# A change to a kernel

A Trainium2 kernel in raw Bass. Each change is traced through the code before it is run; then its result is given, and at the end why.

## The inputs

From the reference program:

~~~python
D_MODEL = 2048
BATCH = 1
SEQ = 256
DEPTH = 2
GRID_W = 64
HEAD_DIM = 128
A_HEADS = 8
A_KV_HEADS = 2
B_HEADS = 4
B_Q_LORA = 512
B_KV_LORA = 256
B_NOPE = 128
B_ROPE = 64
B_V = 128
C_HEADS = 4
WIN_ROWS = 8
WIN_COLS = 16
D_MIX = A_HEADS * HEAD_DIM + B_HEADS * B_V + C_HEADS * HEAD_DIM
Q_BLOCK = 128
ROPE_THETA = 10000.0
NORM_EPS = 1e-6
IN_SPLITS = (
    A_HEADS * HEAD_DIM,
    A_KV_HEADS * HEAD_DIM,
    A_KV_HEADS * HEAD_DIM,
    A_HEADS * HEAD_DIM,
    B_Q_LORA,
    B_KV_LORA,
    B_ROPE,
    B_HEADS * B_V,
    C_HEADS * HEAD_DIM,
    C_HEADS * HEAD_DIM,
    C_HEADS * HEAD_DIM,
    C_HEADS * HEAD_DIM,
)
D_IN = sum(IN_SPLITS)
DEPTH_2 = 1
MIX_WIDTH = D_MODEL
NSA_HEAD_DIM = 64
NSA_HEADS = (MIX_WIDTH // 2) // NSA_HEAD_DIM
NSA_KV_HEADS = max(1, NSA_HEADS // 4)
NSA_GROUP = NSA_HEADS // NSA_KV_HEADS
NSA_WIDTH = NSA_HEADS * NSA_HEAD_DIM
NSA_KV_WIDTH = NSA_KV_HEADS * NSA_HEAD_DIM
CMP_LEN = 32
CMP_STRIDE = 16
CMP_HIDDEN = 128
EPS = 1e-6
def setup_inputs(seed=0):
    out = dict(first_inputs(seed))
    for name, value in second_inputs(seed + 1).items():
        if name != "x":
            out[name + "_2"] = value
    return out
def setup_inputs(seed=0):
    import zlib
    import numpy as np
    out = dict(_drawn_inputs(seed))
    spreads = {}
    factors = {'b_q_norm': 2.673,
     'b_ada_2': 7.85,
     'g_norm_mix_2': 8.0,
     'g_norm_ffn_2': 26.553,
     'g_norm_final_2': 8.058,
     'cmp_pe_k_2': 8.0,
     'cmp_pe_v_2': 43.693,
     'cmp_k_w1_2': 3.299,
     'cmp_k_w2_2': 3.147,
     'g_nsa_out_2': 64.0,
     'g_ret_out_2': 8.0,
     'peer_u_2': 2.669}
    for name, (base, spread) in spreads.items():
        noise = np.random.default_rng([zlib.crc32(name.encode()), seed]).standard_normal(out[name].shape)
        drawn = base * np.exp(spread * noise) if base else spread * noise
        out[name] = __import__('jax').numpy.asarray(drawn.astype(out[name].dtype))
    for name, factor in factors.items():
        out[name] = (out[name] * factor).astype(out[name].dtype)
    return out
~~~

## The kernel

This version passes the check below. Parts that the changes do not touch are left out, as marked.

~~~python
from contextlib import ExitStack
import numpy as np
import concourse.bass as bass
from concourse import mybir
P = 128
F32 = mybir.dt.float32
F32R = mybir.dt.float32r
F16 = mybir.dt.float16
U32 = mybir.dt.uint32
ALU = mybir.AluOpType
ACT = mybir.ActivationFunctionType
AX = mybir.AxisListType.X
SEQ, DM = 256, 2048
T = SEQ // P
KD = DM // P
LAYERS = 2
# ... lines 17 to 20 left out
NSA_HEADS, NSA_D = 16, 64
# ... lines 22 to 27 left out
R = 4
UNIT = 2048
# ... lines 30 to 37 left out
G_EXP = G_WQ + WQ_G
PARTS = 4
PART = KEYS // PARTS
PART_G = PART // R
EXPERT_ORDER = ("U0", "U1", "V0", "U2", "V1", "U3", "V2", "V3")
G_OF = {name: G_EXP + i * PART_G for i, name in enumerate(EXPERT_ORDER)}
HALVED = "V2"
PASS_G = PART_G // 2
# ... lines 46 to 102 left out
class Steps:
    def __init__(self, eng, sem):
        self.eng, self.sem, self.base, self.n = eng, sem, 0, 0
    def region(self, base):
        self.base, self.n = base, 0
    def __call__(self, ins):
        ins.then_inc(self.sem, 1)
        self.n += 1
    def done(self):
        self.eng.wait_ge(self.sem, self.base + self.n)
# ... lines 113 to 120 left out
def block(nc, stream, ada, cond, small, const1, const2, decays, keys, nbr_bias, g_post, g_final, x, out):
    ctx = ExitStack()
    def sb(name, shape, dt=F32):
        return ctx.enter_context(nc.sbuf_tensor(name, shape, dt))
    def sem(name):
        return ctx.enter_context(nc.semaphore(name))
    with ctx:
        X = sb("X", [P, T, DM])
        ring = sb("ring", [P, R, UNIT])
# ... lines 130 to 137 left out
        pairs = []
        with ExitStack() as before_stage:
            pairs.append(before_stage.enter_context(nc.sbuf_tensor("pairs0", [P, 2, 2, SEQ], F32R)))
        stage_h, stage_l = sb("stage_h", [P, 2, SEQ], F32R), sb("stage_l", [P, 2, SEQ], F32R)
# ... lines 142 to 149 left out
        with ExitStack() as before_hh:
            pairs.append(before_hh.enter_context(nc.sbuf_tensor("pairs1", [P, 2, 2, SEQ], F32R)))
        hhl = sb("hhl", [P, KD, 2, SEQ], F32R)
        hh, hl = hhl[:, :, 0, :], hhl[:, :, 1, :]
        wh, wl = sb("wh", [P, 2, UNIT], F32R), sb("wl", [P, 2, UNIT], F32R)
        act_e = [sb("act0", [P, PART, SEQ]), sb("act1", [P, PART, SEQ])]
        ps = ctx.enter_context(nc.psum_tensor("ps", [P, 8, 512], F32))
# ... lines 157 to 190 left out
        gpost = area(ACTS + 6144 + KD * SEQ, DM)
# ... lines 192 to 204 left out
        decay3 = [area(256 + DM, 4, 3 * P), area(WL + 1536, 4, 3 * P)]
# ... lines 206 to 209 left out
        cmp_in = [area(256 + DM, 4, CMP_LEN, NCMP), area(HH + 4096, 4, CMP_LEN, NCMP)]
# ... lines 211 to 218 left out
        flat = [act_e[i][:, :, :].rearrange("p a b -> p (a b)") for i in range(2)]
# ... lines 220 to 238 left out
        gate2row = side
        gfin = area(0, DM, buf=flat[0])
        ysum = [area(4096, T, DM, buf=flat[i]) for i in range(2)]
        ysum2 = area(HH + KD * SEQ, T, DM // 2)
        squares = area(0, T, DM, buf=flat[1])
# ... lines 244 to 255 left out
        grow = area(ACTS + 6144 + KD * SEQ, DM)
# ... lines 257 to 265 left out
        x_done, x_half, xg_done, grow_done = sem("x_done"), sem("x_half"), sem("xg_done"), sem("grow_done")
# ... lines 267 to 291 left out
        rss_done, rrs_done, r_normed = sem("rss_done"), sem("rrs_done"), sem("r_normed")
        r_ready = sem("r_ready")
        nss_done, nrs_done, n_normed, ot_full, ot_done = (sem("nss_done"), sem("nrs_done"), sem("n_normed"),
                                                          sem("ot_full"), sem("ot_done"))
        g1_full = sem("g1_full")
        sc_full, sc_done, sc_done2, routed, rexp_in, rexp_done = sem("sc_full"), sem("sc_done"), sem("sc_done2"), sem("routed"), sem("rexp_in"), sem("rexp_done")
# ... lines 298 to 309 stand in the diff
        TM_N = TM_G + WO_G
        N_TM2 = LAYERS * TM_N
        N_WO2 = N_TM2 + TM2_G
        N_FM = LAYERS * FM_G * R
        N_WQ = N_FM + FM2_G * R
        N_U = N_WQ + WQ_G * R
# ... lines 316 to 318 left out
        def _(sp):
            sp.dma_start(ring[:, 0, :], stream[0]).then_inc(w_ready[0], 16)
            sp.dma_start(SM[:, :], small).then_inc(loaded, 16)
            sp.dma_start(X[:, :, :], x.rearrange("b (t p) d -> p (b t) d", p=P)).then_inc(loaded, 16)
            sp.dma_start(crow, cond.rearrange("p (a b) -> p a b", a=2)).then_inc(cond_ready, 16)
            for s in range(1, R):
                sp.dma_start(ring[:, s, :], stream[s]).then_inc(w_ready[s], 16)
            with sp.Fori(1, GROUPS) as g:
                for s in range(R):
                    sp.wait_ge(lo_done, g * R + (s + 1 - R))
                    sp.dma_start(ring[:, s, :], stream[g * R + s]).then_inc(w_ready[s], 16)
            sp.wait_ge(unit_done, G_OF["V3"] * R)
            sp.dma_start(gfin, g_final).then_inc(gfin_ready, 16)
            for t in range(T):
                sp.wait_ge(fin_ready, t + 1)
                sp.dma_start(out[0, t * P:(t + 1) * P, :], X[:, t, :]).then_inc(out_done, 16)
            sp.wait_ge(out_done, 16 * T)
        @blk.tensor
        def _(pe):
# ... lines 338 to 345 left out
            def split(g, c):
                pe.wait_ge(lo_done, g * R + (c + 1))
# ... lines 348 to 353 left out
            def rows_group(g, n, pair, cols=512, use=None, layer=None, after_first=None, place=(0, 1, 2, 3)):
                pe.wait_ge(tm_free, n + 1)
                for s in range(R):
                    if use is not None:
                        operand_part(use, s)
                    if layer is not None:
                        norm_part(layer, s)
                    split(g, s)
                    for t in range(T):
                        tok = slice(t * P, (t + 1) * P)
                        for kk in range(4):
                            w, k = slice(kk * 512, kk * 512 + cols), 4 * place[s] + kk
                            first, end = s == 0 and kk == 0, s == R - 1 and kk == 3
                            o = ps[:, 2 * pair + t, 0:cols]
                            mm(o, hh[:, k, tok], wh[:, s % 2, w], start=first, stop=False)
                            mm(o, hh[:, k, tok], wl[:, s % 2, w], start=False, stop=False)
                            last = mm(o, hl[:, k, tok], wh[:, s % 2, w], start=False, stop=end)
                    last.then_inc(unit_done, 1)
                    if after_first is not None and s == 0:
                        after_first()
            def up(g, c, n, use=None, halves=None):
                pe.wait_ge(fm_free, n + 1)
                if halves is None:
                    split(g, c)
                else:
                    pe.wait_ge(lo_half, halves)
                for k in range(KD):
                    if halves is not None and k == KD // 2:
                        split(g, c)
                        settle()
                    if use is not None and k % 4 == 0:
                        operand_part(use, k // 4)
                    w = slice(k * P, (k + 1) * P)
                    mm(ps[:, 4 + c, :], wh[:, c % 2, w], hhl[:, k, :, :].rearrange("p a b -> p (a b)"), start=(k == 0), stop=False,
                       skip_group_check=True)
                    last = mm(ps[:, 4 + c, 0:SEQ], wl[:, c % 2, w], hh[:, k, :], start=False, stop=(k == KD - 1),
                              skip_group_check=True)
                last.then_inc(unit_done, 1)
# ... lines 392 to 402 left out
            with pe.Fori(0, LAYERS) as l:
# ... lines 404 to 406 left out
                for p, cols in ((0, 512), (1, TM_END)):
                    rows_group(l * LAYER_G + (TM_G - 2 + p), l * TM_N + (TM_G - 2 + p), p, cols)
                with pe.Fori(0, FM_G) as i:
                    for c in range(R):
                        up(l * LAYER_G + i + TM_G, c, l * FM_C + i * R + c)
                pe.wait_ge(qk_ready, 2 * (l + 1))
                pe.wait_ge(fm_free, (l + 1) * FM_C + R)
                for b in range(5):
                    for half in range(2):
                        for t in range(T):
                            at = (2 * b + half) * HD
# ... lines 418 to 564 left out
            def nscores(i):
                g, br = i // 2, i % 2
                for r in range(4):
                    c, half = nsa_chunk(4 * g + r)
# ... lines 569 to 594 left out
            for i in range(8):
# ... lines 596 to 606 left out
                elif i == 6:
# ... lines 608 to 675 left out
            def batch(n, b, bank):
                pe.wait_ge(hot_done, n + 1)
                for j in range(BATCH):
                    at = (j % 4) * TOKEN_COLS
                    last = mm(ps[:, bank + j // 4, at:at + GATE_PARTS * PART], hot1[:, b, j, :],
                              hot2[:, b, :, j, :], start=True, stop=True)
                last.then_inc(g_full, 1)
# ... lines 683 to 694 stand in the diff
                            up(i + g0, c, i * R + (n0 + c))
                        else:
                            up(i + g0, c, i * R + (n0 + c), halves=i * R + c)
            def down(g, c, first, last_unit):
                split(g, c)
                for t in range(T):
                    tok = slice(t * P, (t + 1) * P)
                    passes = [(stage_h, wh), (stage_h, wl), (stage_l, wh)]
                    for j, (lhs, rhs) in enumerate(passes):
                        for d in range(4):
                            last = mm(ps[:, 4 * t + d, :], lhs[:, c % 2, tok], rhs[:, c % 2, d * 512:(d + 1) * 512],
                                      start=first and j == 0, stop=last_unit and j == 2, skip_group_check=True)
                last.then_inc(unit_done, 1)
            def down_quarter(q):
# ... lines 709 to 715 stand in the diff
                with pe.Fori(g0 + 1, g0 + PART_G - 1) as g:
                    for c in range(R):
                        down(g, c, False, False)
                for c in range(R):
                    down(g0 + PART_G - 1, c, False, c == R - 1)
            def down_half_unit(g, c, p, first, last_unit):
                split(g, c)
                for i2 in range(2):
                    for t in range(T):
                        tok = slice(t * P, (t + 1) * P)
                        for j, (part, rhs) in enumerate(((0, wh), (0, wl), (1, wh))):
                            for d in range(2):
                                at = i2 * (DM // 2) + d * 512
                                last = mm(ps[:, 4 * t + 2 * p + d, :], pairs[c % 2][:, part, i2, tok], rhs[:, c % 2, at:at + 512],
                                          start=first and i2 == 0 and j == 0, stop=last_unit and i2 == 1 and j == 2,
                                          skip_group_check=True)
                last.then_inc(unit_done, 1)
            def down_halves(q):
                pe.wait_ge(g_used, (q + 1) * PART)
                pe.wait_ge(fm_free, N_U + PARTS * PART + R)
                for p in range(2):
# ... lines 737 to 743 stand in the diff
                            down_half_unit(i + g0, c, p, first and c == 0, end and c == R - 1)
                    slots(0, True, False)
                    with pe.Fori(1, PASS_G - 1) as i:
                        slots(i, False, False)
                    slots(PASS_G - 1, False, True)
            for j in range(WQ_G * R):
                up(G_WQ + j // R, j % R, N_WQ + j, use=None if j else LAYERS + 2)
# ... lines 751 to 761 left out
            for c in range(R):
                j = PART - R + c
                if c == 2:
                    pe.wait_ge(g2_done, 1)
# ... lines 766 to 770 left out
                up(G_OF["U0"] + PART_G - 1, c, N_U + j, halves=j)
# ... lines 772 to 777 left out
            down_quarter(PARTS - 1)
        @blk.scalar
        def _(act):
            def f(o, i, func, **kw):
                return nc.scalar.activation(o, i, func, **kw)
            def square_sums(i):
                act.wait_ge(x_done, T * i + 1)
                f(Xn[:, 0, :], X[:, 0, :], ACT.Square, accum_out=ss2[:, 0:1]).then_inc(sq_done, 1)
                for half in range(2):
                    act.wait_ge(x_half if half == 0 else x_done, i + 1 if half == 0 else T * i + 2)
                    cols = slice(half * (DM // 2), (half + 1) * (DM // 2))
                    f(Xn[:, 1, cols], X[:, 1, cols], ACT.Square, accum_out=xs[:, half:half + 1]).then_inc(sq_done, 1)
            def prenorm(i, use, scale, shift, first=0):
                for part in range(4):
# ... lines 792 to 799 left out
                    f(hh[:, 4 * part:4 * part + 4, :], hT[:, 4 * part:4 * part + 4, :], ACT.Copy).then_inc(hh_done, 1)
            def quarters(src):
                return [src[:, 4 * part:4 * part + 4, :] for part in range(4)]
            def high_operand(parts):
                for part in range(4):
                    f(hh[:, 4 * part:4 * part + 4, :], parts[part], ACT.Copy).then_inc(hh_done, 1)
            def high(g, c, free=False, cols=512):
                act.wait_ge(w_ready[c], 16 * (g + 1))
                if not free:
                    act.wait_ge(unit_done, g * R + (c - 1))
                return f(blocks(wh[:, c % 2, :], cols), blocks(ring[:, c, :], cols), ACT.Copy)
            def next_high_halves(g, c):
                g, c = g + (c + 1) // R, (c + 1) % R
                act.wait_ge(unit_done, g * R + (c - 1))
                for half, signal in ((0, hi_half), (1, hi_done)):
                    cols = slice(half * (UNIT // 2), (half + 1) * (UNIT // 2))
                    if half == 0:
                        act.wait_ge(w_ready[c], 16 * (g + 1))
                    f(wh[:, c % 2, cols], ring[:, c, cols], ACT.Copy).then_inc(signal, 1)
            def next_high(g, c, free=False, cols=512):
                high(g + (c + 1) // R, (c + 1) % R, free, cols).then_inc(hi_done, 1)
            def rows_slots(dst, g, col, pair, free=False, cols=512, after=512):
                for c in range(R):
                    next_high(g, c, free and c == 0, cols if c < R - 1 else after)
                rows_out(dst, g, col, pair, cols)
            def rows_out(dst, g, col, pair, cols=512):
                act.wait_ge(unit_done, g * R + R)
                f(dst[:, :, bass.ds(col, cols)], ps[:, 2 * pair:2 * pair + 2, 0:cols], ACT.Copy).then_inc(tm_free, 1)
            def half_out(dst, g, c, chunk):
                act.wait_ge(unit_done, g * R + (c + 1))
                f(dst[:, chunk, :], ps[:, 4 + c, SEQ:2 * SEQ], ACT.Copy).then_inc(half_done, 1)
# ... lines 831 to 834 left out
            high(0, 0, True).then_inc(hi_done, 1)
# ... lines 836 to 838 left out
            with act.Fori(0, LAYERS) as l:
                square_sums(l)
                for b in range(8):
# ... lines 842 to 844 left out
                    for k in (2 * b, 2 * b + 1):
                        ins = f(hh[:, k, :], ps[:, b, (k % 2) * SEQ:(k % 2 + 1) * SEQ], ACT.Copy, scale=gcol[:, k:k + 1])
                    ins.then_inc(nh_done, 1)
# ... lines 848 to 863 left out
                for b in range(0, 5, 2):
                    act.wait_ge(tr_full, 8 * l + (b + 1))
                    f(qkT[:, 2 * b:2 * b + 2, :], ps[:, b, :], ACT.Copy).then_inc(tr_done, 1)
# ... lines 867 to 881 left out
                f(qnT, ps[:, 4:6, :], ACT.Copy).then_inc(lat_done, 1)
                act.wait_ge(unit_done, gl * R + 3)
                f(knT, ps[:, 4:6, :], ACT.Copy).then_inc(lat_done, 1)
                act.wait_ge(unit_done, gl * R + 4)
                f(vB, ps[:, 6:8, :], ACT.Copy).then_inc(lat_done, 1)
                act.sem_inc(hi_done, R)
                gw0 = l * LAYER_G + (TM_G + FM_G + LAT_G)
                def high_heads(part):
                    at = 4 * PLACE[part]
                    f(hh[:, at:at + 4, :], OT[:, 4 * part:4 * part + 4, :], ACT.Copy).then_inc(hh_done, 1)
                for j in range(ROUNDS):
                    if j < ROUNDS - 2:
                        act.wait_ge(t_full, ROUNDS * l + (j + 1))
                        f(probT[j % 2], ps[:, 4:6, :], ACT.Copy).then_inc(pt_done, 1)
                        exps(j + 2)
                    if j == 2:
                        high(gw0, 0).then_inc(hi_done, 1)
# ... lines 899 to 906 left out
                f(probT[1], ps[:, 4:6, :], ACT.Copy).then_inc(pt_done, 1)
# ... lines 908 to 957 left out
            act.sem_inc(hi_done, R)
# ... lines 959 to 978 left out
            for i in range(8):
                act.wait_ge(n_t, i + 1)
                f(nprobT_flat[:, 0:8 * P], ps[:, 4:6, :], ACT.Copy).then_inc(n_pt, 1)
# ... lines 982 to 993 left out
            def nsa_chunks(first):
                for c in range(first, first + 4):
                    act.wait_ge(ot_full, c // 2 + 1)
                    f(OT2[0][:, c, :], ps[:, 2 + (c // 2) % 2, (c % 2) * SEQ:(c % 2 + 1) * SEQ], ACT.Copy,
                      scale=c2("g_nsa")[:, c:c + 1]).then_inc(ot_done, 1)
            def high_part(part, src):
                f(hh[:, 4 * part:4 * part + 4, :], src, ACT.Copy).then_inc(hh_done, 1)
            act.wait_ge(n_full, 8)
            high(G_WO2, 0).then_inc(hi_done, 1)
# ... lines 1003 to 1019 left out
            for i in range(WO_G):
                for c in range(R):
                    if i or c > 1:
                        next_high(G_WO2 + i, c)
                    if i == 1 and c == 0:
                        act.wait_ge(g1_full, 1)
                        act.wait_ge(hl_done, (LAYERS + 2) * 4)
                        f(grow.rearrange("p (a b) -> p a b", a=4), ps[:, 4:8, :], ACT.Copy).then_inc(grow_done, 1)
                    if i and c >= R - T:
                        t = c - (R - T)
                        act.wait_ge(xg_done, i)
                        f(lsquares[:, t, 0:512], X[:, t, (i - 1) * 512:i * 512], ACT.Square,
# ... lines 1032 to 1034 left out
            act.wait_ge(x_done, T * (LAYERS + 2))
            for t in range(T):
                f(Xn[:, t, (WO_G - 1) * 512:DM], X[:, t, (WO_G - 1) * 512:DM], ACT.Square,
# ... lines 1038 to 1040 left out
            def high_v(g, c, q):
                high(g, c)
                chunk = (g - G_OF[f"V{q}"]) * R + c
                f(stage_h[:, c % 2, :], act_e[q % 2][:, chunk, :], ACT.Copy).then_inc(hi_done, 1)
            def high_pair(g, c, chunk):
                high(g, c)
                f(pairs[c % 2][:, 0, :, :], act_e[0][:, bass.ds(chunk, 2), :], ACT.Copy).then_inc(hi_done, 1)
            def down_halves(q):
                for p in range(2):
                    g0 = G_OF[HALVED] + p * PASS_G
                    with act.Fori(0, PASS_G - 1) as i:
                        for c in range(R):
                            high_pair(i + (g0 + (c + 1) // R), (c + 1) % R, i * (2 * R) + 2 * (c + 1))
                    for c in range(R - 1):
                        high_pair(g0 + PASS_G - 1, c + 1, PART - 2 * R + 2 * (c + 1))
                    if p == 0:
                        high_pair(g0 + PASS_G, 0, 0)
                    else:
                        high(G_OF["V3"], 0)
                        act.wait_ge(g_used, PARTS * PART)
                        f(stage_h[:, 0, :], act_e[1][:, 0, :], ACT.Copy).then_inc(hi_done, 1)
                        act.wait_ge(x_done, T * (LAYERS + 5))
                    act.wait_ge(unit_done, (g0 + PASS_G) * R)
                    f(ysum2[:, 0, :], ps[:, 2 * p:2 * p + 2, :], ACT.Copy).then_inc(y_used, 1)
            def down_slots(g, q):
                for c in range(R):
                    high_v(g + (c + 1) // R, (c + 1) % R, q)
            def up_quarter(q):
# ... lines 1069 to 1075 stand in the diff
                        for c in range(R):
                            if c < R - 1 or not ends:
                                next_high_halves(g, c)
                            if c or not begins:
                                half_out(dst, g + (c - 1) // R, (c - 1) % R, j0 + (c - 1))
                            if not begins:
                                shape(dst, n + (c - 4), j0 + (c - 4), ACT.Gelu_apprx_tanh)
                    slots(g0, 0, n0, begins=True)
                    act.wait_ge(g2_full, 1)
                    f(gate2row, ps[:, 0:4, :], ACT.Copy).then_inc(g2_done, 1)
                    with act.Fori(1, PART_G - 1) as i:
                        slots(i + g0, i * R, i * R + n0)
# ... lines 1088 to 1090 left out
                    slots(g, chunk, n0 + chunk, ends=True)
                else:
                    for c in range(R):
# ... lines 1094 to 1096 left out
                        if c > 1:
                            shape(dst, n0 + c - 2, c - 2, ACT.Gelu_apprx_tanh)
                    with act.Fori(1, PART_G - 1) as i:
                        for c in range(R):
                            next_high(i + g0, c)
                            half_out(dst, i + (g0 + (c - 1) // R), (c - 1) % R, i * R + (c - 1))
                            shape(dst, i * R + (n0 + c - 2), i * R + (c - 2), ACT.Gelu_apprx_tanh)
                    for c in range(R - 1):
                        high(g, c + 1).then_inc(hi_done, 1)
                        half_out(dst, g + (c - 1) // R, (c - 1) % R, chunk + c - 1)
                        shape(dst, n0 + chunk + c - 2, chunk + c - 2, ACT.Gelu_apprx_tanh)
# ... lines 1108 to 1117 stand in the diff
                    half_out(dst, g, R - 1, PART - 1)
                    for j in range(PART - R, PART):
                        shape(dst, n0 + j, j, ACT.Gelu_apprx_tanh)
                else:
                    half_out(dst, g, R - 2, PART - 2)
                    shape(dst, n0 + PART - 3, PART - 3, ACT.Gelu_apprx_tanh)
                    half_out(dst, g, R - 1, PART - 1)
                    for j in (PART - 2, PART - 1):
                        shape(dst, n0 + j, j, ACT.Gelu_apprx_tanh)
            def down_quarter(q):
                g0 = G_OF[f"V{q}"]
                with act.Fori(g0, g0 + PART_G - 1) as g:
                    down_slots(g, q)
                g = g0 + PART_G - 1
                for c in range(R - 1):
                    high_v(g, c + 1, q)
                if q < PARTS - 2:
                    high(g + 1, 0).then_inc(hi_done, 1)
# ... lines 1136 to 1141 left out
            f(score[:, 0], ps[:, 0:4, :], ACT.Copy).then_inc(sc_done, 1)
# ... lines 1143 to 1152 left out
            f(ysum[1][:, 0, :], ps[:, 0:4, :], ACT.Copy).then_inc(y_used, 1)
            act.wait_ge(x_done, T * (LAYERS + 3 + PARTS))
            for t in range(T):
                f(squares[:, t, :], X[:, t, :], ACT.Square, accum_out=ss2[:, t:t + 1]).then_inc(fss_done, 1)
        @blk.gpsimd
        def _(pool):
            steps = Steps(pool, pool_step)
            pl = nc.gpsimd
            def rsqrt(parts, mean, out_ap, signal):
                pool.sem_inc(pool_passed, 1)
                for o, src, n in parts:
                    steps(pl.tensor_scalar(o, src, 1.0 / n, EPS, ALU.mult, ALU.add))
                steps.done()
                pl.tensor_tensor(out_ap, mean, power[:, 0:mean.shape[-1]], ALU.pow).then_inc(signal, 1)
            def rstd_of(i, wait_sem, signal):
                pool.wait_ge(wait_sem, 3 * (i + 1))
                pool.sem_inc(pool_passed, 1)
                steps(pl.tensor_tensor(ss2[:, 1:2], xs[:, 0:1], xs[:, 1:2], ALU.add))
                steps.done()
                rsqrt([(ms2, ss2, DM)], ms2, rstd2, signal)
            def group_squares(signal):
                steps(pl.tensor_tensor(yhalf, ypart[:, :, 0:2], ypart[:, :, 2:4], ALU.add))
                steps.done()
                steps(pl.tensor_tensor(ss2, yhalf[:, :, 0], yhalf[:, :, 1], ALU.add))
                steps.done()
                rsqrt([(ms2, ss2, DM)], ms2, rstd2, signal)
            def modulation(first, n):
                with pool.Fori(0, n // 2) as i:
# ... lines 1181 to 1186 left out
            with pool.Fori(0, LAYERS) as l:
# ... lines 1188 to 1202 left out
                pl.tensor_tensor(nb8, nb8, c1("nbr")[:, None, :].to_broadcast([P, 8, SEQ]), ALU.add).then_inc(bias_masked, 1)
# ... lines 1204 to 1212 left out
            pool.wait_ge(x_done, T * (LAYERS + 1))
# ... lines 1214 to 1242 left out
            for j in range(1, PART):
                c = j % R
                for half in range(2):
                    cols = slice(half * (UNIT // 2), (half + 1) * (UNIT // 2))
                    if half:
                        pool.wait_ge(hi_done, u0 + j + 1)
                    else:
                        pool.wait_ge(hi_half, j)
                    pl.tensor_tensor(wl[:, c % 2, cols], ring[:, c, cols], wh[:, c % 2, cols].bitcast(F32),
                                     ALU.subtract).then_inc(lo_done if half else lo_half, 1)
# ... lines 1253 to 1255 left out
        def _(dve):
# ... lines 1257 to 1259 left out
            def normed(i):
                dve.wait_ge(prs_done, i + 1)
                for block in range(4):
                    cols = slice(block * 512, (block + 1) * 512)
                    for t in range(T):
                        ts(Xn[:, t, cols], X[:, t, cols], rstd2[:, t:t + 1], None, ALU.mult).then_inc(xn_done, 1)
            def prenorm(i, use, scale, shift, first=0):
                normed(i)
                def shifted(part):
                    b = 2 * part
                    dve.wait_ge(ht_full, 8 * i + (b + 1))
                    for kk in range(2):
                        k = 2 * b + kk
                        o, src = hT[:, k, :], ps[:, (b + first) % 8, kk * SEQ:(kk + 1) * SEQ]
                        ts(o, src, scale(k), shift(k), ALU.mult, ALU.add).then_inc(ht_dve, 1)
# ... lines 1275 to 1284 left out
            def low_part(src, use, part, at=None):
# ... lines 1286 to 1288 left out
                tt(hl[:, k, :], src, hh[:, k, :].bitcast(F32), ALU.subtract).then_inc(hl_done, 1)
# ... lines 1290 to 1294 left out
            def low(g, c, cols=512):
                dve.wait_ge(hi_done, g * R + (c + 1))
                return tt(blocks(wl[:, c % 2, :], cols), blocks(ring[:, c, :], cols), blocks(wh[:, c % 2, :].bitcast(F32), cols),
                          ALU.subtract)
            def next_low(g, c, cols=512):
                low(g + (c + 1) // R, (c + 1) % R, cols).then_inc(lo_done, 1)
            def column_sum(dst, n, c, chunk):
                dve.wait_ge(half_done, n + 1)
                tt(dst[:, chunk, :], dst[:, chunk, :], ps[:, 4 + c, 0:SEQ], ALU.add).then_inc(fm_free, 1)
# ... lines 1304 to 1309 left out
            def take_modulation(part):
                first, end = MOD_CUTS[part], MOD_CUTS[part + 1]
                cols = slice(first, end)
                pair = mod_parts[:, 2 * first:2 * end].rearrange("p (a b) -> p a b", b=2)
                dve.wait_ge(a_used, 2 * end + 2)
                tt(mod[:, cols], pair[:, :, 0], pair[:, :, 1], ALU.add).then_inc(mod_sum, 1)
                dve.wait_ge(mod_sum, part + 1)
                tt(mod[:, cols], mod[:, cols], small_of("b_ada")[:, cols], ALU.add).then_inc(mod_done, 1)
# ... lines 1318 to 1330 left out
            low(0, 0).then_inc(lo_done, 1)
# ... lines 1332 to 1335 left out
            dve.sem_inc(x_done, 2)
# ... lines 1337 to 1339 left out
            with dve.Fori(0, LAYERS) as l:
# ... lines 1341 to 1346 left out
                for b in range(8):
                    dve.wait_ge(nh_done, l * 8 + (b + 1))
                    for k in (2 * b, 2 * b + 1):
                        ins = stt(hl[:, k, :], ps[:, b, (k % 2) * SEQ:(k % 2 + 1) * SEQ], gcol[:, k:k + 1],
                                  hh[:, k, :].bitcast(F32), ALU.mult, ALU.subtract)
                    ins.then_inc(nl_done, 1)
# ... lines 1353 to 1426 left out
                def maxima(j):
# ... lines 1428 to 1432 left out
                    if i == 3:
                        dve.wait_ge(bias_masked, l + 1)
                        dve.wait_ge(t_full, ROUNDS * l + (j - 1))
                        stt(prob[buf].rearrange("p h t k -> p (h t k)"), pair.rearrange("p h k -> p (h k)"), HD ** -0.5,
                            nbias[:, 2 * buf:2 * buf + 2].rearrange("p h t k -> p (h t k)"), ALU.mult, ALU.add).then_inc(s_masked, 1)
# ... lines 1438 to 1458 left out
                for t in range(T):
                    ins = rotate(qpe[:, t], ps[:, 6, t * 256:(t + 1) * 256].rearrange("p (h n) -> p h n", h=4), qpe2[:, t],
# ... lines 1461 to 1463 left out
                    else:
                        st.done()
                        ins.then_inc(qpe_ready, 1)
# ... lines 1467 to 1472 left out
                dve.sem_inc(lo_done, R)
                dve.wait_ge(shaped, (l + 1) * GATE_CHUNKS)
                g0 = l * LAYER_G + (TM_G + FM_G + LAT_G)
                for j in range(ROUNDS):
# ... lines 1477 to 1482 left out
                    if j == ROUNDS - 2:
                        low(g0, 0).then_inc(lo_done, 1)
# ... lines 1485 to 1519 left out
                stt(X[:, 0, :], Y[:, 0, :], rstd2[:, 0:1], X[:, 0, :], ALU.mult, ALU.add).then_inc(x_done, 1)
                for half in range(2):
                    w = slice(half * (DM // 2), (half + 1) * (DM // 2))
                    stt(X[:, 1, w], Y[:, 1, w], rstd2[:, 1:2], X[:, 1, w], ALU.mult, ALU.add).then_inc(x_done if half else x_half, 1)
                dve.wait_ge(x_done, T * l + 2 * T)
# ... lines 1525 to 1528 left out
            def scales(a, j):
                stt(gsc[:, a, :], mod[:, j * KD:(j + 1) * KD], 1.0, g_pre[:, LAYERS + a, :], ALU.add, ALU.mult).then_inc(gsc_done, 1)
# ... lines 1531 to 1606 left out
            for half in range(2):
                rows = slice(half * 64, half * 64 + 64)
                v.tensor_copy(kcz[rows, half * 2:half * 2 + 2, 0:NCMP],
                              ps[rows, 5, half * 2 * NCMP:(half * 2 + 2) * NCMP].rearrange("p (a b) -> p a b", a=2)).then_inc(kc_done, 1)
            dve.wait_ge(kc_full, 2)
            dve.wait_ge(unit_done, G_CMP * R + R)
            dve.sem_inc(lo_done, R)
# ... lines 1614 to 1630 left out
            tt(cprob, cprob, cmx.unsqueeze(2).to_broadcast([P, 32, NCMP]), ALU.subtract).then_inc(cs_done, 1)
# ... lines 1632 to 1658 left out
            def taken(i):
# ... lines 1660 to 1665 left out
                tt(o, o, ntmp.rearrange("p t r d -> p t (r d)"), ALU.add).then_inc(n_out, 1)
# ... lines 1667 to 1687 left out
            for j in range(2 * T):
                heads = onsa[:, 8 * j:8 * j + 8, :].rearrange("p (f r) d -> p r f d", f=2)
                w = cw[:, 8 * j:8 * j + 8].rearrange("p (r f) -> p r f", f=2)
                ins = tt(heads, ps[:, 4 + j, :].rearrange("p (r f d) -> p r f d", f=2, d=NSA_D),
# ... lines 1692 to 1694 left out
                else:
                    ins.then_inc(co_done, 1)
# ... lines 1697 to 1723 left out
            low(G_WO2, 0).then_inc(lo_done, 1)
# ... lines 1725 to 1737 left out
            for j in range(WO_G * R):
# ... lines 1739 to 1742 left out
                if i and c == 1:
# ... lines 1744 to 1748 left out
                    tt(X[:, :, w], X[:, :, w], Y[:, :, w], ALU.add).then_inc(xg_done, 1)
# ... lines 1750 to 1754 left out
            tt(X[:, :, w], X[:, :, w], Y[:, :, w], ALU.add).then_inc(x_done, T)
# ... lines 1756 to 1758 left out
            dve.wait_ge(x_done, T * (LAYERS + 2))
            prenorm(LAYERS + 1, LAYERS + 2, lambda k: gsc[:, 1, k:k + 1], lambda k: mod[:, 3 * KD + k:3 * KD + k + 1], 4)
            def low_v(g, c, q):
                low(g, c)
                chunk = (g - G_OF[f"V{q}"]) * R + c
                tt(stage_l[:, c % 2, :], act_e[q % 2][:, chunk, :], stage_h[:, c % 2, :].bitcast(F32),
                   ALU.subtract).then_inc(lo_done, 1)
# ... lines 1766 to 1774 left out
            summed = [0]
            def next_sum(lag=1):
                summed[0] += 1
                j = summed[0] - 1 - lag
                if 0 <= j < PART:
                    column_sum(act_e[0], N_U + j, j % R, j)
            def top16(rows, values, indices):
# ... lines 1782 to 1788 left out
                next_sum()
# ... lines 1790 to 1792 left out
                next_sum()
# ... lines 1794 to 1796 left out
                next_sum()
# ... lines 1798 to 1800 left out
                next_sum()
# ... lines 1802 to 1804 left out
            for t in range(T):
# ... lines 1806 to 1809 left out
                st(tt(cand, hv[:, :, 0, :].unsqueeze(3).to_broadcast([P, PEER_HEADS, TOPK, TOPK]),
                      hv[:, :, 1, :].unsqueeze(2).to_broadcast([P, PEER_HEADS, TOPK, TOPK]), ALU.add))
# ... lines 1812 to 1821 left out
                for s, which in ((0, pick_fi), (1, pick_fj)):
# ... lines 1823 to 1829 left out
                    st(v.tensor_reduce(route[:, s, t, :], m3, AX, ALU.add))
                    next_sum()
                    st.done()
                gates = route[:, 2, t, :].rearrange("p (h k) -> p h k", h=PEER_HEADS)
                tt(gates, top_v, top_v[:, :, 0:1].to_broadcast([P, PEER_HEADS, TOPK]), ALU.subtract).then_inc(rexp_in, 1)
            while summed[0] < PART - R - 3:
                next_sum()
            for t in range(T):
                gates = route[:, 2, t, :].rearrange("p (h k) -> p h k", h=PEER_HEADS)
                dve.wait_ge(rexp_done, t + 1)
                st(v.tensor_reduce(hs[:, 0:8], gates, AX, ALU.add))
# ... lines 1841 to 1845 left out
            while summed[0] < PART - R + 1:
                next_sum()
# ... lines 1848 to 1856 left out
            st(stt(of_batches(gate_left), of_batches(ps[:, 2, 0:SEQ]), GATE_SCALE, gate_at[:, :, 0, :, 0], ALU.mult, ALU.subtract))
# ... lines 1858 to 1878 left out
            def gate_sum(n, bank, b):
                dve.wait_ge(g_full, n + 1)
                src = ps[:, bank:bank + 2, :].rearrange("p k c -> p (k c)").rearrange("p (t s i) -> p i t s", t=BATCH, s=4)
                v.tensor_reduce(gsum[b], src[:, :, :, 0:GATE_PARTS], AX, ALU.add).then_inc(sum_step, 1)
            def gated(q, n, t0, b):
                dve.wait_ge(sum_step, n + 1)
                o = act_e[q % 2][:, :, bass.ds(t0, BATCH)]
                stt(o, gsum[b], 1.0 / GATE_SCALE, o, ALU.mult, ALU.mult).then_inc(g_used, 1)
            def first_batch(q):
                hot_first(0, 0)
                hot_second(q, q * PART, 0, 0)
            def gate_ahead(q, n, t0, c):
                hot_first(t0 + BATCH, (c + 1) % 2)
                hot_second(q, n + 1, t0 + BATCH, (c + 1) % 2)
# ... lines 1893 to 1919 stand in the diff
                   ALU.subtract).then_inc(lo_done, 1)
            def take_half(p):
                dve.wait_ge(unit_done, (G_OF[HALVED] + (p + 1) * PASS_G) * R)
                tt(ysum2[:, 1, :], ps[:, 4 + 2 * p:6 + 2 * p, :].rearrange("p a b -> p (a b)"),
# ... lines 1924 to 1930 stand in the diff
                    tt(X[:, t, cols], X[:, t, cols], ysum2[:, t, :], ALU.add).then_inc(x_done, 1)
                dve.wait_ge(x_done, T * (LAYERS + 5 + p))
            def down_halves(q):
                for p in range(2):
                    g0, b0 = G_OF[HALVED] + p * PASS_G, p * PASS_G * R
                    n0, bank = (q + 1) * PART + b0, 2 * (1 - p)
                    if p:
                        take_half(0)
                    with dve.Fori(0, PASS_G - 1) as i:
                        for c in range(R):
                            gate_ahead(q + 1, i * R + (n0 + c), i * (R * BATCH) + (b0 + c) * BATCH, c)
                            gate_take(q + 1, i * R + (n0 + c), i * (R * BATCH) + (b0 + c) * BATCH, c, bank, 4)
                            low_pair(i + (g0 + (c + 1) // R), (c + 1) % R, i * (2 * R) + 2 * (c + 1))
# ... lines 1944 to 1946 left out
                    for c in range(R):
                        n, t0 = n0 + i * R + c, (b0 + i * R + c) * BATCH
# ... lines 1949 to 1951 left out
                        if c < R - 1:
                            low_pair(g0 + i, c + 1, PART - 2 * R + 2 * (c + 1))
                        elif p == 0:
                            low_pair(g0 + i + 1, 0, 0)
                        else:
                            gate_sum(n, bank + 4 * (c % 2), c % 2)
                            gated(q + 1, n, t0, c % 2)
                            dve.wait_ge(g_used, PARTS * PART)
                            low_v(G_OF["V3"], 0, q + 1)
            def up_quarter(q):
                g0 = G_OF[f"U{q}"]
                if q > 1:
# ... lines 1964 to 1974 stand in the diff
                    gate_ahead(q - 1, n + c, t0 + c * BATCH, c)
# ... lines 1976 to 1989 stand in the diff
                g0 = G_OF[f"V{q}"]
                with dve.Fori(g0, g0 + PART_G - 1) as g:
                    for c in range(R):
                        low_v(g + (c + 1) // R, (c + 1) % R, q)
                for c in range(R - 1):
                    low_v(g0 + PART_G - 1, c + 1, q)
# ... lines 1996 to 2005 stand in the diff
            down_quarter(1)
            up_quarter(3)
            dve.wait_ge(shaped, SHAPED_U + PARTS * PART)
            down_halves(2)
            take_half(1)
# ... lines 2011 to 2018 stand in the diff
                stt(X[:, t, :], X[:, t, :], rstd2[:, t:t + 1], gfin, ALU.mult, ALU.mult).then_inc(fin_ready, 1)
def rows_units(w):
    g = w.shape[1] // 512
    return w.reshape(4, 4, P, g, 512).transpose(3, 0, 2, 1, 4).reshape(4 * g, P, UNIT)
def cols_units(w):
# ... lines 2024 to 2038 left out
def weight_stream(a):
    empty = np.zeros((1, P, UNIT), np.float32)
    units = []
    for l in range(LAYERS):
# ... lines 2043 to 2045 left out
        pad = np.zeros((DM, TM_W - 2880), np.float32)
# ... lines 2047 to 2063 left out
    qo = q.reshape(DM, NSA_HEADS, NSA_D)[:, order.reshape(-1)].reshape(DM, 1024)
# ... lines 2065 to 2071 left out
    v = a["peer_v_2"][0].reshape(KEYS, KEYS, DM).transpose(1, 0, 2)
    for name in EXPERT_ORDER:
        q = int(name[1])
        w = (u if name[0] == "U" else v)[q * PART:(q + 1) * PART]
        if name == HALVED:
            w = w.reshape(PART // 2, 2, P, 2, DM // 2).transpose(3, 0, 2, 1, 4).reshape(PART, P, UNIT)
# ... lines 2078 to 2086 left out
def rotary(n):
    half = n // 2
    inv = (1.0 / (np.float32(10000.0) ** (np.arange(0, half, 2, dtype=np.float32) / np.float32(half)))).astype(np.float32)
# ... lines 2090 to 2164 left out
~~~

## The check

Each version is built for the chip and then run in the instruction-level simulator with its race detector on. The run must end, and the outputs must be finite and agree with the reference within bounds. A version can fail by a data race, a semaphore race, a deadlock, NaN or inf, wrong values, a read of memory that it has not written, or a refusal by the build. The simulator fills memory that was never written with NaN and refuses most reads of bytes that still belong to an earlier tile.

## Change 1, to the kernel above

~~~diff
--- before.py
+++ after.py
@@ -298,12 +298,12 @@
         rt_full = sem("rt_full")
         keys_ready = sem("keys_ready")
         hi_done, lo_done = sem("hi_done"), sem("lo_done")
-        hi_half, lo_half = sem("hi_half"), sem("lo_half")
+        hi_half, lo_half, low_step = sem("hi_half"), sem("lo_half"), sem("low_step")
         hh_done, hl_done = sem("hh_done"), sem("hl_done")
         nh_done, nl_done = sem("nh_done"), sem("nl_done")
         hot_step, sum_step, hot_done, g_full, g_used = sem("hot_step"), sem("sum_step"), sem("hot_done"), sem("g_full"), sem("g_used")
         g2_full, g2_done = sem("g2_full"), sem("g2_done")
-        y_used = sem("y_used")
+        y_used, y_bank, y_gate = sem("y_used"), sem("y_bank"), sem("y_gate")
         gfin_ready = sem("gfin_ready")
         frs_done, fss_done, out_done = sem("frs_done"), sem("fss_done"), sem("out_done")
         fin_ready = sem("fin_ready")
@@ -683,12 +683,17 @@
             def up_quarter(q):
                 g0, n0 = G_OF[f"U{q}"], N_U + q * PART
                 b0 = (q - 1) * PART
-                if q > 1:
-                    pe.wait_ge(y_used, 2 * (q - 1))
                 if q == 0:
                     for c in range(R):
                         up(g0, c, n0 + c, halves=c if c else None)
-                with pe.Fori(0 if q else 1, PART_G if q else PART_G - 1) as i:
+                elif q > 1:
+                    for c in range(R):
+                        if c < 2:
+                            pe.wait_ge(y_gate, 2 * (q - 2) + c + 1)
+                        batch(b0 + c, c % 2, 2 * (c % 2))
+                        pe.wait_ge(y_bank, R * (q - 2) + c + 1)
+                        up(g0, c, n0 + c)
+                with pe.Fori(0 if q == 1 else 1, PART_G if q else PART_G - 1) as i:
                     for c in range(R):
                         if q:
                             batch(i * R + (b0 + c), c % 2, 2 * (c % 2))
@@ -709,7 +714,7 @@
                 pe.wait_ge(g_used, (q + 1) * PART)
                 pe.wait_ge(fm_free, N_U + min(q + 2, PARTS) * PART + R)
                 if q == PARTS - 1:
-                    pe.wait_ge(y_used, 2 * PARTS)
+                    pe.wait_ge(y_used, 4)
                 g0 = G_OF[f"V{q}"]
                 for c in range(R):
                     down(g0, c, c == 0, False)
@@ -737,7 +742,7 @@
                     g0, n0 = G_OF[HALVED] + p * PASS_G, (q + 1) * PART + p * PASS_G * R
                     if p:
                         pe.wait_ge(g_used, n0)
-                        pe.wait_ge(y_used, 2 * q + 2)
+                        pe.wait_ge(y_used, 2)
                     def slots(i, first, end):
                         for c in range(R):
                             batch(i * R + (n0 + c), c % 2, 4 * (c % 2) + 2 * (1 - p))
@@ -1069,7 +1074,9 @@
                 g0, dst = G_OF[f"U{q}"], act_e[q % 2]
                 if q > 1:
                     act.wait_ge(unit_done, g0 * R)
-                    f(ysum[q % 2][:, 0, :], ps[:, 0:4, :], ACT.Copy).then_inc(y_used, 1)
+                    for half in range(2):
+                        cols = slice(half * (DM // 2), (half + 1) * (DM // 2))
+                        f(ysum[q % 2][:, 0, cols], ps[:, 2 * half:2 * half + 2, :], ACT.Copy).then_inc(y_gate, 1)
                 g, chunk, n0 = g0 + PART_G - 1, PART - R, N_U + q * PART
                 if q == 0:
                     def slots(g, j0, n, begins=False, ends=False):
@@ -1108,10 +1115,11 @@
                 if q == 0:
                     high(g + 1, 0).then_inc(hi_done, 1)
                 elif q == PARTS - 1:
+                    high(g + 1, 0).then_inc(hi_half, 1)
                     act.wait_ge(g_used, q * PART)
-                    high_pair(g + 1, 0, 0)
+                    f(pairs[0][:, 0, :, :], act_e[0][:, 0:2, :], ACT.Copy).then_inc(hi_done, 1)
                 else:
-                    high(g + 1, 0)
+                    high(g + 1, 0).then_inc(hi_half, 1)
                     act.wait_ge(g_used, q * PART)
                     f(stage_h[:, 0, :], act_e[(q - 1) % 2][:, 0, :], ACT.Copy).then_inc(hi_done, 1)
                 if q == 0:
@@ -1893,27 +1901,49 @@
             def gate_take(q, n, t0, c, bank=0, apart=2):
                 gate_sum(n, bank + apart * (c % 2), c % 2)
                 gated(q, n, t0, c % 2)
-            def gate_slots(q, g, i, begins=False):
+            def gate_slots(q, g, i, begins=False, pieces=None):
                 dst = act_e[(q + 1) % 2]
                 for c in range(R):
                     n, t0 = i * R + (q * PART + c), i * R * BATCH + c * BATCH
                     gate_ahead(q, n, t0, c)
                     gate_take(q, n, t0, c)
                     low(g + (c + 1) // R, (c + 1) % R).then_inc(lo_done, 1)
+                    if pieces is not None and 0 <= pieces + c < 12:
+                        add_piece(q - 1, pieces + c)
                     if c or not begins:
                         column_sum(dst, i * R + (N_U + (q + 1) * PART + c - 1), (c - 1) % R, i * R + (c - 1))
+            def block_of(p):
+                return slice(p * 512, (p + 1) * 512)
             def take_sum(q):
                 y = ysum[q % 2]
-                dve.wait_ge(g2_done, 1)
+                for p in range(R):
+                    tt(y[:, 1, block_of(p)], ps[:, 4 + p, :], gate2row[:, block_of(p)], ALU.mult).then_inc(y_bank, 1)
+            def add_piece(q, piece):
+                y, (p, step) = ysum[q % 2], divmod(piece, 3)
+                w = block_of(p)
+                if piece == 0:
+                    dve.wait_ge(y_gate, 2 * (q + 1))
+                    dve.wait_ge(y_bank, R * (q + 1))
+                st.done()
+                if step == 0:
+                    st(tt(y[:, 0, w], y[:, 0, w], gate2row[:, w], ALU.mult))
+                else:
+                    ins = tt(X[:, step - 1, w], X[:, step - 1, w], y[:, step - 1, w], ALU.add)
+                    if p == R - 1:
+                        ins.then_inc(x_done, 1)
+                    else:
+                        st(ins)
+            def take_last():
+                y = ysum[1]
                 tt(y[:, 1, :], ps[:, 4:8, :].rearrange("p a b -> p (a b)"), gate2row, ALU.mult).then_inc(y_used, 1)
-            def add_sum(q):
-                y = ysum[q % 2]
-                dve.wait_ge(y_used, 2 * (q + 1) + 2 * (q // 3))
+            def add_last():
+                y = ysum[1]
+                dve.wait_ge(y_used, 6)
                 st(tt(y[:, 0, :], y[:, 0, :], gate2row, ALU.mult))
                 st.done()
                 for t in range(T):
                     tt(X[:, t, :], X[:, t, :], y[:, t, :], ALU.add).then_inc(x_done, 1)
-                dve.wait_ge(x_done, T * (LAYERS + 3 + q + q // 3))
+                dve.wait_ge(x_done, T * (LAYERS + 3 + PARTS))
             def low_pair(g, c, chunk):
                 low(g, c)
                 tt(pairs[c % 2][:, 1, :, :], act_e[0][:, bass.ds(chunk, 2), :], pairs[c % 2][:, 0, :, :].bitcast(F32),
@@ -1924,7 +1954,7 @@
                    gate2row[:, p * (DM // 2):(p + 1) * (DM // 2)], ALU.mult).then_inc(y_used, 1)
             def add_half(p):
                 cols = slice(p * (DM // 2), (p + 1) * (DM // 2))
-                dve.wait_ge(y_used, 2 * (PARTS - 2) + 2 * (p + 1))
+                dve.wait_ge(y_used, 2 * (p + 1))
                 st(tt(ysum2[:, 0, :], ysum2[:, 0, :], gate2row[:, cols], ALU.mult))
                 st.done()
                 for t in range(T):
@@ -1964,11 +1994,17 @@
                     dve.wait_ge(unit_done, g0 * R)
                     take_sum(q - 2)
                 dve.wait_ge(shaped, SHAPED_U + q * PART)
-                gate_slots(q - 1, g0, 0, True)
-                if q > 1:
-                    add_sum(q - 2)
-                with dve.Fori(1, PART_G - 1) as i:
-                    gate_slots(q - 1, i + g0, i)
+                if q == 1:
+                    gate_slots(0, g0, 0, True)
+                    with dve.Fori(1, PART_G - 1) as i:
+                        gate_slots(0, i + g0, i)
+                else:
+                    gate_slots(q - 1, g0, 0, True, -1)
+                    for i in range(1, 4):
+                        gate_slots(q - 1, g0 + i, i, False, R * i - 1)
+                    dve.wait_ge(x_done, T * (LAYERS + 1 + q))
+                    with dve.Fori(4, PART_G - 1) as i:
+                        gate_slots(q - 1, i + g0, i)
                 g, n, t0 = g0 + PART_G - 1, q * PART - R, SEQ - R * BATCH
                 dst, chunk = act_e[q % 2], PART - R
                 for c in range(R - 1):
@@ -1976,14 +2012,17 @@
                     gate_take(q - 1, n + c, t0 + c * BATCH, c)
                     low(g, c + 1).then_inc(lo_done, 1)
                     column_sum(dst, N_U + q * PART + chunk + c - 1, (c - 1) % R, chunk + c - 1)
+                if q == PARTS - 1:
+                    first_batch(q)
                 gate_sum(n + R - 1, 2 * ((R - 1) % 2), (R - 1) % 2)
                 gated(q - 1, n + R - 1, t0 + (R - 1) * BATCH, (R - 1) % 2)
-                dve.wait_ge(g_used, q * PART)
+                dve.wait_ge(hi_half, PART - 1 + q)
+                tt(wl[:, 0, :], ring[:, 0, :], wh[:, 0, :].bitcast(F32), ALU.subtract).then_inc(low_step, 1)
+                dve.wait_ge(hi_done, (g + 1) * R + 1)
                 if q == PARTS - 1:
-                    low_pair(g + 1, 0, 0)
-                    first_batch(q)
+                    tt(pairs[0][:, 1, :, :], act_e[0][:, 0:2, :], pairs[0][:, 0, :, :].bitcast(F32), ALU.subtract).then_inc(lo_done, 1)
                 else:
-                    low_v(g + 1, 0, q - 1)
+                    tt(stage_l[:, 0, :], act_e[(q - 1) % 2][:, 0, :], stage_h[:, 0, :].bitcast(F32), ALU.subtract).then_inc(lo_done, 1)
                 for j in (PART - 2, PART - 1):
                     column_sum(dst, N_U + q * PART + j, j % R, j)
             def down_quarter(q):
@@ -1996,10 +2035,11 @@
                 if q < PARTS - 2:
                     first_batch(q + 1)
                     low(g0 + PART_G, 0).then_inc(lo_done, 1)
-            while summed[0] < PART + 1:
+            first_batch(0)
+            while summed[0] < PART:
                 next_sum()
             low(G_OF["U1"], 0).then_inc(lo_done, 1)
-            first_batch(0)
+            next_sum()
             up_quarter(1)
             down_quarter(0)
             up_quarter(2)
@@ -2011,8 +2051,8 @@
             add_half(1)
             down_quarter(3)
             dve.wait_ge(unit_done, GROUPS * R)
-            take_sum(3)
-            add_sum(3)
+            take_last()
+            add_last()
             dve.wait_ge(frs_done, 1)
             dve.wait_ge(gfin_ready, 16)
             for t in range(T):
~~~

### Trace

1. Hunks in order.
 - New semaphores: low_step, y_bank, y_gate.
 - PE `up_quarter`: for q>1 the first four slots are peeled, with `y_gate` and `y_bank` waits replacing `y_used`. The loop starts at 1 except for q==1.
 - PE `down_quarter` and `down_halves`: the `y_used` limits become 4 and 2.
 - ACT `up_quarter`: the copy of banks 0-3 becomes two halves incrementing `y_gate`. `high(g+1,0)` now increments `hi_half`.
 - DVE: `take_sum` goes bank by bank, and `add_sum` becomes twelve `add_piece` calls in slots 1 to 12. `take_last`/`add_last` are new, and the `y_used` limits change.
 - DVE tail: `low_step`, a `hi_half` wait, and `first_batch(3)` moved earlier. `first_batch(0)` also moves ahead of the last sums.

2. Sizes. `ysum` is `area(4096, T, DM, buf=flat[i])`, so it covers floats 4096..8191 of act_e[i]. One chunk is 256 floats, so y is chunks 16..31: y[:,0] is 16..23 and y[:,1] is 24..31. The span fits PART=32, PART_G=8, PASS_G=4, BATCH=8, and a batch then covers two banks.

3. PE, q=2. Slot 0 waits y_gate 1 and writes banks 0,1; ACT's first half read exactly 0,1. Slot 1 waits y_gate 2 and writes banks 2,3. Slots 2 and 3 reuse those banks. Batch n needs `hot_done` n+1, which `gate_ahead(n-1)` gives after `gate_take(n-2)` has read that bank pair and waited on `sum_step`. `up(g0,c)` waits y_bank c+1, the increment of the read of bank 4+c. For q=3 the limits are y_gate 3,4 and y_bank 5..8, matching one more set of 2 and 4. PE at bank 4 beside DVE at bank 5 is a different bank, so no collision arises.

4. Could these waits form a cycle? ACT's halves wait only for `unit_done, g0*R`, and so does `take_sum`. Batch 0's hot data comes from `first_batch(q-1)` in the previous `down_quarter`. Batch 1 needs `gate_ahead` of slot 0, behind `shaped` of the earlier quarter. Nothing there waits on a peeled unit.

5. `take_sum` lost `dve.wait_ge(g2_done, 1)`. Is gate2row still ordered? PE has `if c == 2: pe.wait_ge(g2_done, 1)` in the U0 tail. DVE then waits `unit_done, g0 * R` for U2, incremented by later PE units. The ACT write therefore precedes the read transitively.

6. Pieces. Offset -1 at i=0 gives pieces 0,1,2 at c=1..3. Offset 3 gives 3..6, 7 gives 7..10, and 11 gives piece 11 at i=3, c=0; the bound 12 stops the rest. Each p has three steps: scale y[:,0,w], add t=0, add t=1. `st.done()` precedes each piece, so the scaled block has landed before it is added. y[:,1] was scaled in `take_sum`, and piece 0 waits `y_bank, R*(q+1)` and `y_gate, 2*(q+1)`. For outer q=2 the call is add_piece(0): limits 2 and 4, ysum[0]. For q=3 they are 4 and 8, ysum[1]. These agree with `take_sum(q-2)`.

7. x_done. Only p=3, steps 1 and 2, increments it: two per quarter, equal to T. The waits T*(LAYERS+3) and T*(LAYERS+4) match. `add_half` then gives +5 and +6, and `add_last` +7 = LAYERS+3+PARTS. ACT's wait at LAYERS+5 still means the first half.

8. Can the new quarter overwrite y while pieces read it? For q=2, dst is act_e[0], the same buffer. Chunk 16 is written by `half_out` after unit 16, which needs lo_done from slot 15, after piece 11 in slot 12. VectorE's queue is strict FIFO by the Trainium skill's PSUM page. Completion is also covered explicitly: pieces 0..9 go through `st.done()` by piece 10. Pieces 10 and 11 read t=0 block 3 (chunks 22,23) and t=1 block 3 (chunks 30,31). Those chunks are touched only after later lows, which DVE issues behind `dve.wait_ge(x_done, ...)`. The gated values go to the other act_e buffer. No overlap is found.

9. y_used now counts ACT p=0, take_half(0), ACT p=1, take_half(1), take_last and ACT final: 6 in all. PE's limits 2 and 4, add_half's 2 and 4, and add_last's 6 match. The second pass cannot contribute before PE passes its limit of 2.

10. The tail with hi_half. U0 gives one increment per unit 1..31, PART-1, and quarters 1, 2, 3 add one each. The DVE waits of PART-1+q are PART, PART+1, PART+2. Pool only waits up to PART-1 and PE's `lo_half` is untouched. ACT increments after `high`, whose wait is unit_done (g+1)*R-1, so unit (g,2), the last reader of wh/wl slot 0, has finished. The wl write is therefore safe.

11. `dve.wait_ge(g_used, q*PART)` is removed. ACT waits the same value before the stage copy that increments hi_done, and DVE waits hi_done (g+1)*R+1 before reading act_e chunk 0. That restores the order. DVE issues the last `gated` before waiting for hi_half or hi_done, so no cycle appears. lo_done comes once, on the second subtraction, following the wl subtraction in the same FIFO, as the SP reload of ring slot 0 needs. low_step has no waiter. Operand shapes equal those in `low`, `low_v` and `low_pair`.

12. `first_batch(3)` now runs before the last gate_sum. That gate_sum reads banks 2,3, and batch 3*PART in `down_halves` p=0 also targets banks 2,3. Can PE write early? `down_halves` opens with `pe.wait_ge(g_used, (q + 1) * PART)` = 3*PART, which includes the last gated. Hot buffer 0 was last read by batch R-2, already awaited through g_full. The order of batches is unchanged.

13. `first_batch(0)` precedes the last sums. `next_sum` to summed=PART gives j=PART-2, then low(U1,0), then j=PART-1. ACT issues `high(g+1,0)` before the last half_out, so low's wait is met; PE's U1 start needs only sums up to n-R. The definitions and areas of hot1/hot2 are left out, so aliasing with the last route steps cannot be checked.

14. Forecast. Every count, bank and removed wait closes in printed lines. The riskiest access is the deferred reading of y inside act_e while the same quarter fills it. It is closed by slot 12 preceding the low of unit 16 and by the x_done wait before the loop from 4. The remaining doubt is the unseen hot helpers. A pass is expected.

Verdict before the run: it passes the check (chance of passing: 84 in 100).

### Result

The version failed with a semaphore race.

~~~text
SemaphoreRace: DVE (I-13156) increments semaphore 210:lo_done from 256 to 257 and is not ordered after SP (I-15233)'s wait for it >= 256, which can be met by Pool (I-10369) (incremented it to 256) and also by this update: on hardware the wait may pass after either.
~~~

## Trying a fix

SP's reload wait for `lo_done` >= 256 counts Pool's increment to 256, but DVE's increment to 257 is ordered after neither. Pool's loop over `range(1, PART)` ends with U0's last unit; 256 is then likely `G_OF["U1"] * R`, and 257 comes from `low(G_OF["U1"], 0)`. That call waits for `hi_done` 257, and ACT's `high` before it waits only for `unit_done` 255, so Pool may still be subtracting for the last unit. Before the change, the sum for j = PART-1 waited for `half_done` of that unit, which PE ran after Pool's increment. The new `while summed[0] < PART` stops at j = PART-2, so `low` overtakes that sum. DVE must first observe Pool's 256. A direct wait supplies this and keeps the early `low`. The later tails advance `lo_done` from DVE alone.

~~~diff
--- before.py
+++ after.py
@@ -2039,4 +2039,5 @@
             while summed[0] < PART:
                 next_sum()
+            dve.wait_ge(lo_done, G_OF["U1"] * R)
             low(G_OF["U1"], 0).then_inc(lo_done, 1)
             next_sum()
~~~

The wait orders DVE's 257 after Pool's 256, the increment that SP counted, so a late SP wait is harmless. Pool's last subtraction needs only `hi_done` for U0's last unit, and PE's earlier units need sums that DVE has already issued, so no cycle appears. The count rests on group numbering that is partly unprinted. The larger doubt is a fault this one hid, such as an alias of `hot1` or `hot2` under the moved `first_batch` calls, or the deferred pieces. Chance of passing: 83 in 100.

The patched version passed the check.

The run confirms the added wait; the patched version was not run on a chip. It cures the fault and keeps the early `low`, giving up only DVE's overlap with Pool's last subtraction. That ACT's `high` "waits only for `unit_done` 255" is false: it also waits for `w_ready[0]`, which does not order it after Pool's 256. "DVE must first observe" is too strong: for SP's wait, an order of the increment to 257 after that wait would do as well. The group numbering was a guess at left-out lines, marked likely. No other place to mend shows.

## Why change 1 failed

The checker's rule: an increment that a wait did not count is safe when ordered after the wait, or after the increments the wait counted. Before the change, `half_done`, `unit_done` and PE's `split` for the last unit of U0 gave the second order. PE's `split` has SP's threshold and could likewise read an unfinished `wl`. By the code, a chip could likely be harmed if Pool lags (not run).

The trace in hindsight. Step 13 went wrong. It checked that "low's wait is met" and that PE's `fm_free` limit was satisfied, but did not ask who else increments `lo_done` or what the moved `next_sum()` had been holding back. It treated the sum as arithmetic only, although `dve.wait_ge(half_done, n + 1)` inside it was a link between two engines. The printed Pool loop `for j in range(1, PART)` signals `lo_done`, so the other producer was in sight.

Step 14's statement that every removed wait closes was therefore false. Steps 8 and 11 are not touched by this fault, and the patched version keeps the lines that both read.

To carry over. When an increment is moved ahead of a wait at a handover between two engines that share one counting semaphore, check each wait that does not count the new producer's first increment but that this increment could help to meet: that increment must be ordered after the wait, or after the previous producer's increments that the wait counted. Include waits hidden in helpers such as `next_sum`.
